# A change to a kernel

A Trainium2 kernel in raw Bass. Each change is traced through the code before it is run; then its result is given, and at the end why.

## The inputs

From the reference program:

~~~python
D_MODEL = 1024
BATCH = 1
SEQ = 512
DEPTH = 1
D_MIX = D_MODEL
D_REC = D_MIX // 2
D_ATT = D_MIX - D_REC
N_LRU_BLOCKS = 8
LRU_BLOCK = D_REC // N_LRU_BLOCKS
LRU_C = 8.0
CONV_WIDTH = 4
HEAD_DIM = 64
N_HEADS = D_ATT // HEAD_DIM
DILATED_PATTERNS = ((128, 1), (512, 4), (2048, 16))
ROPE_THETA = 10000.0
NORM_EPS = 1e-6
NEG_INF = -1e30
D_IN_PROJ = 2 * D_REC + 4 * D_ATT
SPLIT_IDX = (D_REC, 2 * D_REC, 2 * D_REC + D_ATT, 2 * D_REC + 2 * D_ATT, 2 * D_REC + 3 * D_ATT)
DEPTH_2 = 2
GRID_W = 64
CTX_LEN = 256
Q_BLOCK = 128
EPS = 1e-6
N_MOD = 6
A_HEADS = D_MODEL // 256
A_VDIM = 2 * HEAD_DIM
B_HEADS = D_MODEL // 128
B_KV_HEADS = B_HEADS // 4
B_GROUP = B_HEADS // B_KV_HEADS
A_Q = A_HEADS * 2 * HEAD_DIM
A_K = A_HEADS * 2 * HEAD_DIM
A_V = A_HEADS * A_VDIM
B_Q = B_HEADS * HEAD_DIM
B_K = B_KV_HEADS * HEAD_DIM
B_V = B_KV_HEADS * HEAD_DIM
EVEN_SPLITS = [A_Q, A_Q + A_K, A_Q + A_K + A_V, A_Q + A_K + A_V + B_Q, A_Q + A_K + A_V + B_Q + B_K]
MLA_NOPE = 64
def setup_inputs(seed=0):
    out = dict(first_inputs(seed))
    for name, value in second_inputs(seed + 1).items():
        if name != "x":
            out[name + "_2"] = value
    return out
def setup_inputs(seed=0):
    import zlib
    import numpy as np
    out = dict(_drawn_inputs(seed))
    spreads = {}
    factors = {'conv_b': 4.05,
     'b_rg_a': 8.0,
     'b_rg_x': 8.0,
     'b_ada_2': 4.578,
     'norm_mix_2': 3.808,
     'a_qk_norm_2': 6.244,
     'diff_lambda_2': 4.528,
     'a_subln_2': 2.972,
     'b_qk_norm_2': 8.0,
     'mla_q_norm_2': 8.0,
     'mla_kv_norm_2': 5.1,
     'mla_qk_norm_2': 8.0}
    for name, (base, spread) in spreads.items():
        noise = np.random.default_rng([zlib.crc32(name.encode()), seed]).standard_normal(out[name].shape)
        drawn = base * np.exp(spread * noise) if base else spread * noise
        out[name] = __import__('jax').numpy.asarray(drawn.astype(out[name].dtype))
    for name, factor in factors.items():
        out[name] = (out[name] * factor).astype(out[name].dtype)
    return out
~~~

## The kernel

This version passes the check below. Parts that the changes do not touch are left out, as marked.

~~~python
from contextlib import ExitStack
import numpy as np
import concourse.bass as bass
from concourse import mybir
ALU = mybir.AluOpType
ACT = mybir.ActivationFunctionType
F32 = mybir.dt.float32
FR = mybir.dt.float32r
I32 = mybir.dt.int32
U32 = mybir.dt.uint32
AX = mybir.AxisListType.X
D = 1024
# ... lines 13 to 35 left out
def constants():
    ident = np.eye(128, dtype=np.float32)
# ... lines 38 to 47 left out
    def grid(dim):
# ... lines 49 to 51 left out
        row, col = (t // 64).astype(np.float32), (t % 64).astype(np.float32)
# ... lines 53 to 55 left out
        both = np.stack([c_, s_], 1).astype(np.float32)
# ... lines 57 to 59 left out
class Counts:
    def __init__(self, nc, ctx, known):
        self.nc, self.ctx, self.known = nc, ctx, known
        self.sems, self.n, self.found, self.bank = {}, {}, {}, {}
# ... lines 64 to 67 left out
    def up(self, name, *key, by=1):
        n = self.n[name] = self.n.get(name, 0) + by
        self.found[(name, *key)] = n
        return self.sem(name), by
# ... lines 72 to 77 left out
class Engine:
    def __init__(self, name, engine, counts):
        self.name, self.e, self.c, self.seen = name, engine, counts, {}
    def up(self, name, *key, by=1):
        return self.c.up(name, *key, by=by)
    def read(self, *label):
        return self.c.sem(f"read{self.c.bank[label][0]}"), 1
    def bank_of(self, label):
        return self.c.bank[label][0]
    def wait_ge(self, name, *key):
        if name == "read":
            b, v = self.c.bank[key]
            name = f"read{b}"
        elif name == "full":
            name = f"full{self.c.bank[key][0]}"
            v = self.c.value(name, key)
        else:
            v = self.c.value(name, key)
        if self.seen.get(name, 0) < v:
            self.e.wait_ge(self.c.sem(name), v)
            self.seen[name] = v
class Banks:
    def __init__(self, engine, counts):
        self.e, self.c, self.n = engine, counts, {}
    def fill(self, b, *label):
        n = self.n.get(b, 0)
        if n and self.e.seen.get(f"read{b}", 0) < n:
            self.e.e.wait_ge(self.c.sem(f"read{b}"), n)
            self.e.seen[f"read{b}"] = n
        self.n[b] = n + 1
        self.c.bank[label] = (b, n + 1)
        return b
    def full(self, *label):
        return self.e.up(f"full{self.c.bank[label][0]}", *label)
def program(nc, T, out, known):
    ctx = ExitStack()
    with ctx:
        C = Counts(nc, ctx, known)
        v, s, g, pe, sp = nc.vector, nc.scalar, nc.gpsimd, nc.tensor, nc.sync
        V, S, G, P, Q = (Engine("V", v, C), Engine("S", s, C), Engine("G", g, C), Engine("P", pe, C),
                         Engine("Q", sp, C))
        K = Banks(P, C)
        arena = nc.sbuf_tensor("AR", [128, 207 * 256], F32)
        AR = arena.__enter__()
        arena.__exit__(None, None, None)
        RWX = [ctx.enter_context(nc.sbuf_tensor("RW3", [128, 4096], FR))]
        ctx.enter_context(nc.sbuf_tensor("gap0", [128, 71 * 256], F32))
        RX = ctx.enter_context(nc.sbuf_tensor("RX", [128, 3200], FR))
        RA = ctx.enter_context(nc.sbuf_tensor("RA", [128, 1664], FR))
        ctx.enter_context(nc.sbuf_tensor("gap1", [128, 40 * 256 - 4864], F32))
        RW = [ctx.enter_context(nc.sbuf_tensor(f"RW{i}", [128, 4096], FR)) for i in range(3)] + RWX
        PS = ctx.enter_context(nc.psum_tensor("PS", [128, 8, 512], F32))
        psf = PS[:].rearrange("p b n -> p (b n)")
        def bank(b):
            return PS[:, b, :]
        class Region:
            def __init__(self, kb, size):
                self.at, self.end = int(kb * 256), int((kb + size) * 256)
# ... lines 136 to 143 left out
        GB = [AR[:, (24 + 4 * i) * 256:(28 + 4 * i) * 256] for i in range(4)]
        MS = Region(40, 4)
        RB0, RB1 = (AR[:, (44 + 4 * i) * 256:(48 + 4 * i) * 256] for i in range(2))
        M = Region(52, 11)
        XN0, H0, F0 = 63 * 256, 87 * 256, 111 * 256
        SLOT = [AR[:, (175 + 16 * i) * 256:(191 + 16 * i) * 256] for i in range(2)]
        SLOT += [AR[:, (111 + 16 * i) * 256:(127 + 16 * i) * 256] for i in range(4)] + [AR[:, 16 * 256:32 * 256]]
        XN6 = AR[:, XN0:XN0 + 24 * 256].rearrange("p (j d) -> p j d", j=6)
# ... lines 152 to 163 left out
        ident, sel, mask, inv = M.take(128), M.take(384), M.take(512), M.take(32)
# ... lines 165 to 174 left out
        MC = {j: M.take(16).rearrange("p (k m) -> p k m", m=2) for j in (0, 1, 3, 4)}
        MG = {1: M.take(16).rearrange("p (k m) -> p k m", m=2), 4: M.take(16).rearrange("p (k m) -> p k m", m=2)}
# ... lines 177 to 245 left out
        def slot_freed(e, slot, key):
# ... lines 247 to 255 left out
            elif kind == "oute":
                e.wait_ge("full", "oute", key[1], 5)
            elif kind == "outo":
                e.wait_ge("full", "outo", key[1], 3)
# ... lines 260 to 266 stand in the diff
                e.wait_ge("used1", key)
        RS, SSQ = {}, {}
        def rstd_mem(tag, n, tmp=None):
            tmp = st(3 * n) if tmp is None else tmp
# ... lines 271 to 303 left out
                e.wait_ge("full", "adab", l, j, ada_groups(l, j)[-1][0], 1)
# ... lines 305 to 317 left out
        def pe_ada_mm(l, j, h, b, k0=0, k1=8):
# ... lines 319 to 400 left out
        NORM = {"n1": (X, XN6, 4, 0, -1, (0, 1)), "nc": (CX, XN6[:, 4:6, :], 2, 4, 0, (0, 1)),
# ... lines 402 to 438 left out
        def pe_hT(tag, behind=None):
# ... lines 440 to 458 left out
        def dve_hT(tag):
            sh, sc = MC[NORM[tag][5][0]], MG[NORM[tag][5][1]]
# ... lines 461 to 470 left out
        def act_hT(tag):
            sh, sc = MC[NORM[tag][5][0]], MG[NORM[tag][5][1]]
            mod_wait(S, tag)
            n = 0
            for c in range(8):
                for pi, (j0, nj, m_) in enumerate(HTP[tag]):
                    n += 1
                    if n % 2 == 0:
                        S.wait_ge("full", "hT", tag, c, pi)
                        s.activation(hT_of(tag)[:, c, 128 * j0:128 * (j0 + nj)],
                                     bank(S.bank_of(("hT", tag, c, pi)))[:, 0:128 * nj], ACT.Identity,
                                     bias=sh[:, c, m_:m_ + 1], scale=sc[:, c, m_:m_ + 1])\
# ... lines 483 to 490 stand in the diff
                rest, self.fill = list(fill), []
                for i in range(n):
# ... lines 493 to 498 stand in the diff
                        uses = qp_use[r_]
                        u["cell"] = QP[r_][len(uses) % 2]
                        u["cell_before"] = uses[-2] if len(uses) >= 2 else None
                        uses.append((tag, i))
        def pool_attn(A):
            for i, u in enumerate(A.units):
                r_ = u["row"]
                if u["cell_before"]:
                    G.wait_ge("full", "sc", *u["cell_before"])
# ... lines 508 to 543 stand in the diff
                    nn = u["nk"] // 128
                    b = K.fill(6 + (i // 2 if A.mixed else i) % 2, "pv", A.tag, i)
                    P.wait_ge("read", "tr", A.tag, i)
                    u["vready"](P)
                    ptc = A.Pt[i % len(A.Pt)]
                    for k in range(nn):
                        m = pe.matmul(bank(b)[:, 0:128], ptc[:, 128 * k:128 * k + 128], u["v"](k), start=(k == 0),
                                      stop=(k == nn - 1))
                    m.then_inc(*K.full("pv", A.tag, i))
                i = step - 4
# ... lines 554 to 556 left out
        def act_exp(A, i):
            u = A.units[i]
            nk, p0 = u["nk"], 2 * (i % 2)
            pc = A.Pb[i % len(A.Pb)]
            if i >= 4:
                if A.units[i - 4].get("skip"):
                    S.wait_ge("mix2", A.tag, i - 3)
# ... lines 564 to 570 stand in the diff
            ex.then_inc(*(S.up("exp", A.tag, i) if A.masked else S.read("sc", A.tag, i)))
        def act_attn(A, fill=None):
            n = len(A.units)
            for step in range(n + 4):
                i = step - 1
                if A.mixed and 0 <= i < n and A.units[i].get("mix"):
                    pc = A.Pb[i % len(A.Pb)]
                    S.wait_ge("mixr", A.tag, i)
                    S.wait_ge("read", "sc", A.tag, i)
                    s.activation(pc[:, 0:A.units[i]["nk"]], pc[:, 0:A.units[i]["nk"]], ACT.Copy,
                                 scale=A.rd[:, i % 8:i % 8 + 1]).then_inc(*S.up("mixs", A.tag, i))
                if step < n:
                    act_exp(A, step)
                i = step - 2
                if 0 <= i < n and i % 2 == 0 and not A.units[i].get("skip"):
                    nk = A.units[i]["nk"]
                    if i >= len(A.Pt):
                        S.wait_ge("full", "pv", A.tag, i - len(A.Pt))
                    S.wait_ge("full", "tr", A.tag, i)
                    s.copy(A.Pt[i % len(A.Pt)][:, 0:nk], psf[:, 2048:2048 + nk]).then_inc(*S.read("tr", A.tag, i))
                i = step - 4
                if 0 <= i < n:
                    for it in A.fill[i]:
                        fill(it)
        def dve_max(A, i):
            u = A.units[i]
            nk, p0 = u["nk"], 2 * (i % 2)
            nm = A.mx[:, i % 8:i % 8 + 1]
            sc_ = psf[:, 512 * p0:512 * p0 + nk]
            V.wait_ge("full", "sc", A.tag, i)
            if i >= 8:
                V.wait_ge("exp", A.tag, i - 8) if A.masked else V.wait_ge("read", "sc", A.tag, i - 8)
            if A.masked:
                if i >= 4:
                    V.wait_ge("full", "tr", A.tag, i - 4)
                v.tensor_tensor_reduce(out=A.Pb[i % len(A.Pb)][:, 0:nk], in0=sc_, in1=mask[:, u["moff"]:u["moff"] + nk],
                                       scale=1.0, scalar=-3e38, op0=ALU.add, op1=ALU.max, accum_out=nm)\
                    .then_inc(*V.read("sc", A.tag, i))
                V.wait_ge("read", "sc", A.tag, i)
                v.tensor_scalar(nm, nm, -1.0, None, ALU.mult).then_inc(*V.up("mx", A.tag, i))
            else:
                v.tensor_reduce(nm, sc_, AX, ALU.max, negate=True).then_inc(*V.up("mx", A.tag, i))
        def dve_mid(A, i):
            rd = A.rd[:, i % 8:i % 8 + 1]
# ... lines 615 to 620 left out
        def dve_attn(A, fill=None):
            n = len(A.units)
            for step in range(n + 4):
# ... lines 624 to 629 left out
                if odd:
                    nk = A.units[i]["nk"]
                    pc, p_ = A.Pb[i % len(A.Pb)], A.Pb[(i - 1) % len(A.Pb)]
# ... lines 633 to 638 left out
                if 0 <= i < n and i % 2 and not A.units[i].get("skip"):
                    nk = A.units[i]["nk"]
                    k = i - (len(A.Pt) if not A.mixed else 2 * len(A.Pt))
                    if not A.mixed and i >= len(A.Pt):
                        V.wait_ge("full", "pv", A.tag, i - len(A.Pt))
                    if A.mixed and i >= 2:
                        V.wait_ge("full", "pv", A.tag, i - 2)
                    V.wait_ge("full", "tr", A.tag, i)
                    v.tensor_copy(A.Pt[i % len(A.Pt)][:, 0:nk], psf[:, 2048:2048 + nk])\
                        .then_inc(*V.read("tr", A.tag, i))
                i = step - 3
                if 0 <= i < n and not A.units[i].get("skip"):
                    u = A.units[i]
                    b, vo, dv = V.bank_of(("pv", A.tag, i)), u.get("vo", 0), u["dv"]
                    V.wait_ge("full", "pv", A.tag, i)
                    if A.mixed:
                        v.tensor_copy(u["out"], bank(b)[:, vo:vo + dv]).then_inc(*V.read("pv", A.tag, i))
                    else:
                        V.wait_ge("rd", A.tag, i)
                        v.tensor_scalar(u["out"], bank(b)[:, vo:vo + dv], A.rd[:, i % 8:i % 8 + 1], None, ALU.mult)\
                            .then_inc(*V.read("pv", A.tag, i))
                i = step - 4
# ... lines 661 to 680 stand in the diff
                for j in range(nts):
                    b = K.fill(n % 4, key, h, j)
                    n += 1
                    for c in range(8):
                        m = pe.matmul(bank(b), OT[:, c, 128 * j:128 * j + 128], w[:, c, :], start=(c == 0),
# ... lines 686 to 692 stand in the diff
                    dst = OT[:, c, 128 * j0:128 * (j0 + nj)]
                    if scale_blk is not None and c < 4:
                        s.activation(dst, src, ACT.Copy, scale=scale_blk).then_inc(*S.read("ot", key, k))
                    else:
# ... lines 697 to 703 stand in the diff
                    dst = OT[:, c, 128 * j0:128 * (j0 + nj)]
                    if scale_blk is not None and c < 4:
                        v.tensor_scalar(dst, src, scale_blk, None, ALU.mult).then_inc(*V.read("ot", key, k))
                    else:
                        v.tensor_copy(dst, src).then_inc(*V.read("ot", key, k))
# ... lines 709 to 711 left out
            for h in range(2):
                for j in range(nts):
                    gi = GB[1] if j < 4 else GB[2]
# ... lines 715 to 720 left out
        def pool_outproj(key, tmps):
            n = 0
            for h in range(2):
                for j in range(OUTP[key]):
                    dst = XALL[:, j, 512 * h:512 * h + 512]
                    G.wait_ge("read", key, h, j)
# ... lines 727 to 1075 left out
        units = []
# ... lines 1077 to 1085 left out
        fills = [("lru", i) for i in range(5)] + fine(-1, 2) + [("silu_gb", j) for j in range(4)]
# ... lines 1087 to 1220 left out
                v.scalar_tensor_tensor(mixb[:, j, :], mixb[:, j, :], RS["mix"][1][:, j:j + 1], GB[0], ALU.mult,
                                       ALU.mult).then_inc(*V.up("x1", j, 0))
# ... lines 1223 to 1225 left out
        QK = AR[:, F0:F0 + 14 * 768].rearrange("p (b t) -> p b t", b=14)
        VV = AR[:, F0 + 10752:F0 + 14592].rearrange("p (j n) -> p j n", j=6)
# ... lines 1228 to 1255 left out
        def dve_swap_mul(dst, src, tab, nh, q_, name, *key):
            dv = dst.rearrange("p (h r e f) -> p h r e f", h=nh, r=2, e=2)
# ... lines 1258 to 1268 left out
        behind = [(1, 4), (1, 5)]
# ... lines 1270 to 1338 left out
        def dve_even():
            for kind, *ij in EVEN:
                if kind == "hT":
                    dve_hT("ne")
                elif kind == "hn":
# ... lines 1344 to 1347 left out
                    r_ = RS[("h", i, j)][1]
# ... lines 1349 to 1369 left out
                    else:
                        t = v.tensor_tensor(heads(U_), heads(A_),
                                            gq4[:, tset, :].unsqueeze(1).broadcast_to([128, nh, 64]), ALU.mult)
# ... lines 1373 to 1378 left out
        def QK_ready(e):
            e.wait_ge("read", "hturn", *HTS[-1])
            e.wait_ge("read", "hturn", *HTS[-2])
        def VV_ready(e):
            e.wait_ge("vvb", 5)
# ... lines 1384 to 1389 stand in the diff
            for h in range(4):
                for c in range(2):
                    units.append(dict(q=QK[64 * c:64 * c + 64, h, 128 * j:128 * j + 128], k=QK[:, 4 + h, k0:k0 + nk],
                                      row=c, nk=nk, dv=128, ready=QK_ready, vready=VV_ready,
                                      v=lambda k, h=h, k0=k0: VV[:, k0 // 128 + k, 128 * h:128 * h + 128],
                                      out=O6[:, j, 128 * h:128 * h + 128], skip=(c == 0), mix=(c == 1)))
        ATA = Attn("ea", units, Pb4, PTb)
        units = []
        for j in range(6):
            k0, nk = (0, 768) if j < 4 else (512, 256)
            for h in range(8):
# ... lines 1401 to 1410 stand in the diff
        sq = AR[:, H0 + 4608:H0 + 5120]
        def pe_fillB(it):
            pass
        def act_fillB(it):
            if it[0] == "sq":
                j = it[1]
                S.wait_ge("read", "pv", "ea", 45)
                S.wait_ge("read", "pv", "ea", 47)
                if j:
                    S.wait_ge("sub", j - 1)
                s.activation(sq, O6[:, j, 0:512], ACT.Square).then_inc(*S.up("subsq", j))
            if it[0] == "rstd":
                act_rstd("sub")
        def dve_fillB(it):
# ... lines 1425 to 1433 left out
            if it[0] == "mul":
                j = it[1]
                o3 = O6[:, j, 0:512].rearrange("p (h f) -> p h f", f=128)
                V.wait_ge("rs", "sub")
                v.tensor_tensor(o3, o3, RS["sub"][1][:, 4 * j:4 * j + 4].unsqueeze(2).broadcast_to([128, 4, 128]),
# ... lines 1439 to 1449 stand in the diff
        MLAST = {0: "oute", 1: "outo"}
        XDRAM = {0: T["x_rows"], 1: out.rearrange("a t d -> (a t) d")}
# ... lines 1452 to 1455 left out
        PIECE_AT = {l: {p: i for i, p in enumerate(PIECES[l])} for l in range(2)}
        lt, tk = AR[0:16, H0 + 768:H0 + 1536], AR[0:48, H0:H0 + 512]
        vals, idxu = AR[0:48, H0 + 512:H0 + 576], AR[0:48, H0 + 576:H0 + 640].bitcast(U32)
        idxf = AR[0:48, H0 + 640:H0 + 704]
        def dims(l):
            return (6, 96, 96) if l == 0 else (4, 64, 128)
        def moe_mem(l):
            R = dims(l)[1]
# ... lines 1464 to 1475 left out
        def raw_half(key, hf):
            w = weight(key)
            nk = w.shape[1] // 2
# ... lines 1479 to 1494 left out
        def pe_topk(l):
            nts = dims(l)[0]
# ... lines 1497 to 1523 left out
        def dve_topk(l):
            nts = dims(l)[0]
# ... lines 1526 to 1566 left out
        def act_aff(l):
            nts = dims(l)[0]
# ... lines 1569 to 1618 left out
        def pe_experts(l):
            nts, R, Mc = dims(l)
            xs, yo, ac, xF, aF, XT = moe_mem(l)
            nb_ = 0
            def use(key, outs, op):
                for hf in range(2):
                    i = PIECE_AT[l][(key, hf)]
                    k0 = 4 * key[3] + 2 * hf
# ... lines 1627 to 1719 left out
        def dve_experts(l):
            nts, R, Mc = dims(l)
# ... lines 1722 to 1774 left out
        def pe_experts1():
            xs = moe_mem(1)[0]
            nb_ = 0
            for kind, e, h in moe_order():
# ... lines 1779 to 1792 left out
                else:
# ... lines 1794 to 1802 left out
                    for c in range(4):
                        op = aF1[e % 2][:, c, 64 * h:64 * h + 64] if kind == "down" else xF1[e % 2][:, 4 * h + c, :]
                        for q_ in range(2):
                            m = pe.matmul(bank(b)[64 * q_:64 * q_ + 64, :], op, w[:, c, 512 * q_:512 * q_ + 512],
                                          start=(h == 0 and c == 0), stop=(h == 1 and c == 3),
                                          tile_position=(0, 64 * q_))
# ... lines 1809 to 1857 left out
        def pool_experts(l):
            nts, R, Mc = dims(l)
            xs, yo, ac, xF, aF, XT = moe_mem(l)
            def gather(e):
# ... lines 1862 to 1865 left out
                g.indirect_dma_start(xs[e % 3], None, T["h_rows"],
                                     bass.IndirectOffsetOnAxis(ap=IDX[0:R, e:e + 1], axis=0))\
                    .then_inc(*G.up(f"gath{e % 3}", l, e, by=16))
            def scatter(e):
                if l == 0:
                    G.wait_ge("read", "down", l, e, 0)
                    G.wait_ge("read", "down", l, e, 1)
                else:
                    G.wait_ge("read", "down1", e)
                G.wait_ge("xw", l)
                if e:
                    G.wait_ge("scat", l, e - 1)
                g.indirect_dma_start(XDRAM[l], bass.IndirectOffsetOnAxis(ap=IDX[0:R, e:e + 1], axis=0), yo[e % 2], None,
                                     compute_op=ALU.add).then_inc(*G.up("scat", l, e, by=16))
            G.wait_ge("read", MLAST[l], 1, OUTP[MLAST[l]] - 1)
# ... lines 1881 to 1886 left out
        def act_moe(l):
            tag = f"m{l}"
            if l:
                S.wait_ge("full", "route", 0, 0)
# ... lines 1891 to 1897 stand in the diff
            s.preload_act_table_set("exp_and_others")
            act_experts1() if l else act_experts(l)
        def dve_moe(l):
            tag = f"m{l}"
            res_wait(V, MLAST[l])
# ... lines 1903 to 1922 left out
        def sp_moe(l):
            nts = dims(l)[0]
# ... lines 1925 to 2004 left out
        def dve_odd():
# ... lines 2006 to 2035 left out
            for i, (j0, nj) in enumerate(((0, 4), (4, 2))):
                V.wait_ge("full", "ck", i)
                v.tensor_scalar(ckT[:, 128 * j0:128 * (j0 + nj)], bank(6 + i)[:, 0:128 * nj], col("mla_kv_norm_2"), None,
                                ALU.mult).then_inc(*V.read("ck", i))
        STM = [(AR[:, o_:o_ + 512], AR[:, p_:p_ + 384], AR[:, p_ + 384:p_ + 512], AR[:, p_ + 512:p_ + 544])
               for o_, p_ in ((XN0 + 4096, XN0 + 4608), (H0 + 4608, H0 + 5120), (F0 + 15808, XN0 + 5152))]
        UP = [(j, False) for j in range(6)] + [(j, True) for j in range(4)]
        def up_free(e, gi, k):
            n = 10 * gi + k - 3
            if n >= 0:
                e.wait_ge("full", "ut", n // 10, n % 10)
            else:
                e.wait_ge("full", "ck", 1)
# ... lines 2049 to 2055 stand in the diff
                b = K.fill(6, "ut", gi, k)
                P.wait_ge("upU", gi, k)
                if not UP[k][1]:
                    P.wait_ge("upk", gi, k)
                U_ = STM[(10 * gi + k) % 3][1]
                for h in range(4):
                    m = pe.transpose(bank(b)[0:96, 128 * h:128 * h + 128], U_[:, 96 * h:96 * h + 96], ident)
                m.then_inc(*K.full("ut", gi, k))
            if i < 10:
                j, isq = UP[i]
                b = K.fill(7, "up", gi, i)
                if isq:
                    weight_wait(P, ("qup",))
                    w = weight(("qup",))
                    for c in range(2):
                        P.wait_ge("read", "cq", c)
                    for c in range(2):
                        m = pe.matmul(bank(b)[:, 0:384], cqT[:, c, 128 * j:128 * j + 128],
                                      w[:, c, 384 * gi:384 * gi + 384], start=(c == 0), stop=(c == 1))
                else:
                    weight_wait(P, ("kvup",))
                    w = weight(("kvup",))
                    for c in range(2):
                        P.wait_ge("read", "ck", c)
                    m = pe.matmul(bank(b), ckT[:, 128 * j:128 * j + 128], w[:, 0, 512 * gi:512 * gi + 512], start=True,
                                  stop=True)
                m.then_inc(*K.full("up", gi, i))
        def act_up(gi, i):
            if 0 <= i - 3 < 10:
                k = i - 3
                j, isq = UP[k]
                grp_free(S, gi)
                S.wait_ge("full", "ut", gi, k)
                s.copy(GRP[gi % 2][0 if isq else 1][:, :, 128 * j:128 * j + 128],
                       bank(6)[0:96, :].rearrange("p (h t) -> p h t", h=4)).then_inc(*S.read("ut", gi, k))
            if i < 10:
                j, isq = UP[i]
                A_, U_, W_, q_ = STM[(10 * gi + i) % 3]
                up_free(S, gi, i)
                S.wait_ge("full", "up", gi, i)
                if isq:
                    s.copy(A_[:, 0:384], bank(7)[:, 0:384]).then_inc(*S.up("upA", gi, i))
                    s.activation(U_, bank(7)[:, 0:384], ACT.Square).then_inc(*S.read("up", gi, i))
                else:
                    s.copy(A_, bank(7)).then_inc(*S.up("upA", gi, i))
                    s.activation(U_[:, 0:256].rearrange("p (h f) -> p h f", h=4),
                                 bank(7).rearrange("p (h f) -> p h f", h=4)[:, :, 0:64], ACT.Square)\
                        .then_inc(*S.read("up", gi, i))
            if 0 <= i - 1 < 10:
                k = i - 1
                n_ = 8 if UP[k][1] else 4
                q_ = STM[(10 * gi + k) % 3][3]
                S.wait_ge("upa", gi, k)
                s.activation(q_[:, 8 + n_:8 + 2 * n_], q_[:, 8:8 + n_], ACT.Ln).then_inc(*S.up("upy"))
                S.wait_ge("upy")
                s.activation(q_[:, 8 + n_:8 + 2 * n_], q_[:, 8 + n_:8 + 2 * n_], ACT.Exp, scale=-0.5)\
                    .then_inc(*S.up("upy", gi, k))
        def dve_up(gi, i):
# ... lines 2114 to 2168 left out
        def pool_up(gi, i):
            k = i - 1
            if 0 <= k < 10 and not UP[k][1]:
                j = UP[k][0]
                A_, U_, W_, q_ = STM[(10 * gi + k) % 3]
                grp_free(G, gi)
                G.wait_ge("read", "up", gi, k)
                g.tensor_copy(GRP[gi % 2][2][:, j, :].rearrange("p (h f) -> p h f", h=4),
                              A_.rearrange("p (h f) -> p h f", h=4)[:, :, 64:128]).then_inc(*G.up("upv", gi, j))
                G.wait_ge("kr", 5)
# ... lines 2179 to 2201 stand in the diff
            pe_bcols()
            pe_ada(-1, 0, 7)
            pe_ada(-1, 1, 6)
# ... lines 2205 to 2209 left out
            pe_attn(AT1, pe_fill1)
            pe_ybT()
            pe_wout()
# ... lines 2213 to 2219 stand in the diff
            pe_ada(1, 2, 7)
            pe_hT("no")
# ... lines 2222 to 2232 stand in the diff
            dve_bcols()
            dve_ada(-1, 0)
            dve_ada(-1, 1)
# ... lines 2236 to 2245 left out
            dve_attn(AT1, dve_fill1)
# ... lines 2247 to 2252 left out
            dve_tables()
            dve_even()
            V.wait_ge("full", "even", 4, 5)
# ... lines 2256 to 2262 stand in the diff
            dve_moe(0)
            dve_ada(1, 1)
            V.wait_ge("xr", 0)
            dve_norm("no")
            dve_ada(1, 2)
            dve_hT("no")
            dve_tables_odd()
# ... lines 2270 to 2279 stand in the diff
            act_loads()
            s.preload_act_table_set("natural_log_exp_and_others")
            act_silu()
# ... lines 2283 to 2292 left out
            act_attn(AT1, act_fill1)
# ... lines 2294 to 2297 left out
            act_rstd("mix")
            s.preload_act_table_set("natural_log_exp_and_others")
            act_grid()
            S.wait_ge("x1", 3)
            act_norm("ne")
            act_even()
# ... lines 2304 to 2310 stand in the diff
            s.preload_act_table_set("natural_log_exp_and_others")
            S.wait_ge("xr", 0)
            act_norm("no")
            act_hT("no")
            act_gmt()
# ... lines 2316 to 2325 stand in the diff
            g.memset(WAX, 0.0).then_inc(*G.up("wax0", 0))
            g.memset(sl, 0.0).then_inc(*G.up("slz"))
            g.memset(sl2, 0.0).then_inc(*G.up("slz", 0))
# ... lines 2329 to 2340 stand in the diff
            for i, (key, src) in enumerate(LOADS):
                slot, no, (k, n) = LOAD_AT[key]
                if i == 1:
                    sp_loads()
                    Q.wait_ge("d0", "x")
# ... lines 2346 to 2351 left out
                if key == ("ada", 1, 2, 1):
                    Q.wait_ge("scat", 0, 15)
                    sp.dma_start(XALL, T["x_rows"].rearrange("(j p) d -> p j d", p=128))\
                        .then_inc(*Q.up("xr", 0, by=16))
                if slot == 2 and key[0:2] in (("ada", 0), ("ada", 1)) or key[0:2] in (("gate", 0), ("up", 0)):
                    Q.wait_ge("full", "oute", 1, 5)
# ... lines 2358 to 2364 stand in the diff
                sp.dma_start(dst if len(src.shape) == 2 else dst.rearrange("p (c n) -> p c n", c=k), src).then_inc(*Q.up(f"w{slot}", key, by=16))
            Q.wait_ge("scat", 1, 15)
        tensor()
# ... lines 2368 to 2398 left out
~~~

## The check

Each version is built for the chip and then run in the instruction-level simulator with its race detector on. The run must end, and the outputs must be finite and agree with the reference within bounds. A version can fail by a data race, a semaphore race, a deadlock, NaN or inf, wrong values, a read of memory that it has not written, or a refusal by the build. The simulator fills memory that was never written with NaN and refuses most reads of bytes that still belong to an earlier tile.

## Change 1, to the kernel above

~~~diff
--- before.py
+++ after.py
@@ -260,7 +260,7 @@
             elif kind == "odd":
                 e.wait_ge("full", "odd", 5)
             elif kind in ("qup", "kvup"):
-                e.wait_ge("full", "pv", "o3", 15)
+                e.wait_ge("full", "up", 3, 9)
             elif key[1] == 0:
                 e.wait_ge("split", key, 1)
             else:
@@ -483,8 +483,9 @@
                             .then_inc(*S.read("hT", tag, c, pi))
         qp_use = [[], []]
         class Attn:
-            def __init__(self, tag, units, Pb, Pt, masked=False, fill=()):
+            def __init__(self, tag, units, Pb, Pt, masked=False, fill=(), fills=None, Rb=None):
                 self.tag, self.units, self.Pb, self.Pt, self.masked = tag, units, Pb, Pt, masked
+                self.Rb = Rb
                 self.mx, self.den, self.rd = st(16), st(8), st(8)
                 self.mixed = bool(units[-1].get("mix"))
                 n = len(units)
@@ -493,6 +494,8 @@
                     k = -(-len(rest) // (n - i))
                     self.fill.append(rest[:k])
                     rest = rest[k:]
+                if fills is not None:
+                    self.fill = [fills.get(i, []) for i in range(n)]
                 for i, u in enumerate(units):
                     r_ = u.get("row")
                     if r_ is not None:
@@ -508,36 +511,40 @@
                 u["ready"](G)
                 G.wait_ge("qz", 0)
                 g.tensor_copy(u["cell"][64 * r_:64 * r_ + 64, :], u["q"]).then_inc(*G.up("qp", A.tag, i))
+        def pe_scores(A, i):
+            u = A.units[i]
+            p0, nk = 2 * (i % 2), u["nk"]
+            K.fill(p0, "sc", A.tag, i)
+            if nk > 512:
+                K.fill(p0 + 1, "sc2", A.tag, i)
+                K.n[p0 + 1] -= 1
+            u["ready"](P)
+            if u.get("row") is not None:
+                P.wait_ge("qp", A.tag, i)
+            q = u["cell"] if u.get("row") is not None else u["q"]
+            for a in range(0, nk, 512):
+                e_ = min(nk, a + 512)
+                m = pe.matmul(PS[:, p0 + a // 512, 0:e_ - a], q, u["k"][:, a:e_], start=True, stop=True)
+            m.then_inc(*K.full("sc", A.tag, i))
+        def pe_turn_p(A, i):
+            pc = A.Pb[i % len(A.Pb)]
+            K.fill(4, "tr", A.tag, i)
+            if A.units[i].get("mix"):
+                P.wait_ge("mix2", A.tag, i)
+            else:
+                P.wait_ge("exp", A.tag, i) if A.masked else P.wait_ge("read", "sc", A.tag, i)
+            for k in range(A.units[i]["nk"] // 128):
+                m = pe.transpose(PS[:, 4 + k // 4, 128 * (k % 4):128 * (k % 4) + 128],
+                                 pc[:, 128 * k:128 * k + 128], ident)
+            m.then_inc(*K.full("tr", A.tag, i))
         def pe_attn(A, fill=None):
             n = len(A.units)
             for step in range(n + 4):
                 if step < n:
-                    i, u = step, A.units[step]
-                    p0, nk = 2 * (i % 2), u["nk"]
-                    K.fill(p0, "sc", A.tag, i)
-                    if nk > 512:
-                        K.fill(p0 + 1, "sc2", A.tag, i)
-                        K.n[p0 + 1] -= 1
-                    u["ready"](P)
-                    if u.get("row") is not None:
-                        P.wait_ge("qp", A.tag, i)
-                    q = u["cell"] if u.get("row") is not None else u["q"]
-                    for a in range(0, nk, 512):
-                        e_ = min(nk, a + 512)
-                        m = pe.matmul(PS[:, p0 + a // 512, 0:e_ - a], q, u["k"][:, a:e_], start=True, stop=True)
-                    m.then_inc(*K.full("sc", A.tag, i))
+                    pe_scores(A, step)
                 i = step - 2
                 if 0 <= i < n and not A.units[i].get("skip"):
-                    pc = A.Pb[i % len(A.Pb)]
-                    K.fill(4, "tr", A.tag, i)
-                    if A.units[i].get("mix"):
-                        P.wait_ge("mix2", A.tag, i)
-                    else:
-                        P.wait_ge("exp", A.tag, i) if A.masked else P.wait_ge("read", "sc", A.tag, i)
-                    for k in range(A.units[i]["nk"] // 128):
-                        m = pe.transpose(PS[:, 4 + k // 4, 128 * (k % 4):128 * (k % 4) + 128],
-                                         pc[:, 128 * k:128 * k + 128], ident)
-                    m.then_inc(*K.full("tr", A.tag, i))
+                    pe_turn_p(A, i)
                 i = step - 3
                 if 0 <= i < n and not A.units[i].get("skip"):
                     u = A.units[i]
@@ -564,7 +571,7 @@
                 else:
                     S.wait_ge("full", "tr", A.tag, i - 4)
             if i >= 8:
-                S.wait_ge("rd", A.tag, i - 8)
+                S.wait_ge("rd", A.tag, i - 8 + (i % 2 == 0 and A.Rb is not None))
             S.wait_ge("mx", A.tag, i)
             ex = s.activation(pc[:, 0:nk], pc[:, 0:nk] if A.masked else psf[:, 512 * p0:512 * p0 + nk], ACT.Exp,
                               bias=A.mx[:, i % 8:i % 8 + 1], accum_out=A.den[:, i % 8:i % 8 + 1])
@@ -661,20 +668,120 @@
                 if 0 <= i < n:
                     for it in A.fill[i]:
                         fill(it)
+        def pool_pairs(A, fill=None):
+            n = len(A.units)
+            for step in range(n + 4):
+                if step < n and A.units[step].get("row") is not None:
+                    u = A.units[step]
+                    r_ = u["row"]
+                    if u["cell_before"]:
+                        G.wait_ge("full", "sc", *u["cell_before"])
+                    u["ready"](G)
+                    G.wait_ge("qz", 0)
+                    g.tensor_copy(u["cell"][64 * r_:64 * r_ + 64, :], u["q"]).then_inc(*G.up("qp", A.tag, step))
+                i = step - 2
+                if i % 2 and 0 <= i < n:
+                    G.wait_ge("rd", A.tag, i)
+                    if i >= 4:
+                        G.wait_ge("full", "pv", A.tag, i - 4)
+                    g.tensor_copy(A.Rb[i // 2 % 2].rearrange("p (r f) -> p r f", r=2),
+                                  A.rd[:, (i - 1) % 8:(i - 1) % 8 + 2].unsqueeze(2).broadcast_to([128, 2, 64]))\
+                        .then_inc(*G.up("rb", A.tag, i))
+                i = step - 4
+                if 0 <= i < n:
+                    for it in A.fill[i]:
+                        fill(it)
+        def pe_pairs(A, fill=None):
+            n = len(A.units)
+            for step in range(n + 4):
+                if step < n:
+                    pe_scores(A, step)
+                i = step - 2
+                if 0 <= i < n:
+                    pe_turn_p(A, i)
+                i = step - 3
+                if i % 2 and 0 <= i < n:
+                    nn = A.units[i]["nk"] // 128
+                    b = K.fill(6 + i // 2 % 2, "pv", A.tag, i)
+                    P.wait_ge("rb", A.tag, i)
+                    P.wait_ge("read", "tr", A.tag, i)
+                    A.units[i]["vready"](P)
+                    pe.transpose(bank(b)[:, 128:256], A.Rb[i // 2 % 2], ident)
+                    for k in range(nn):
+                        for r_ in range(2):
+                            u = A.units[i - 1 + r_]
+                            ptc = A.Pt[(i - 1 + r_) % len(A.Pt)]
+                            m = pe.matmul(bank(b)[64 * r_:64 * r_ + 64, 0:128], u["v"](k),
+                                          ptc[:, 128 * k:128 * k + 128], start=(k == 0), stop=(k == nn - 1),
+                                          tile_position=(0, 64 * r_))
+                    m.then_inc(*K.full("pv", A.tag, i))
+                i = step - 4
+                if 0 <= i < n:
+                    for it in A.fill[i]:
+                        fill(it)
+        def pt_free(e, A, i):
+            k = i - len(A.Pt)
+            if k >= 0:
+                e.wait_ge("full", "pv", A.tag, k + 1 - k % 2)
+        def act_pairs(A, fill=None):
+            n = len(A.units)
+            for step in range(n + 4):
+                i = step - 2
+                if i % 2 and 0 <= i < n:
+                    nk = A.units[i]["nk"]
+                    pt_free(S, A, i)
+                    S.wait_ge("full", "tr", A.tag, i)
+                    s.copy(A.Pt[i % len(A.Pt)][:, 0:nk], psf[:, 2048:2048 + nk]).then_inc(*S.read("tr", A.tag, i))
+                if step < n:
+                    act_exp(A, step)
+                i = step - 4
+                if 0 <= i < n:
+                    for it in A.fill[i]:
+                        fill(it)
+        def dve_pairs(A, fill=None):
+            n = len(A.units)
+            for step in range(n + 4):
+                if step < n:
+                    dve_max(A, step)
+                i = step - 1
+                if i % 2 and 0 <= i < n:
+                    a = (i - 1) % 8
+                    V.wait_ge("read", "sc", A.tag, i - 1)
+                    V.wait_ge("read", "sc", A.tag, i)
+                    if i >= 8:
+                        V.wait_ge("rb", A.tag, i - 8)
+                    v.reciprocal(A.rd[:, a:a + 2], A.den[:, a:a + 2]).then_inc(*V.up("rd", A.tag, i))
+                i = step - 2
+                if i % 2 == 0 and 0 <= i < n:
+                    nk = A.units[i]["nk"]
+                    pt_free(V, A, i)
+                    V.wait_ge("full", "tr", A.tag, i)
+                    v.tensor_copy(A.Pt[i % len(A.Pt)][:, 0:nk], psf[:, 2048:2048 + nk])\
+                        .then_inc(*V.read("tr", A.tag, i))
+                i = step - 4
+                if i % 2 and 0 <= i < n:
+                    b = V.bank_of(("pv", A.tag, i))
+                    V.wait_ge("full", "pv", A.tag, i)
+                    v.tensor_tensor(A.units[i]["out"], bank(b)[:, 0:128], bank(b)[:, 128:256], ALU.mult)\
+                        .then_inc(*V.read("pv", A.tag, i))
+                if 0 <= i < n:
+                    for it in A.fill[i]:
+                        fill(it)
         OUTP = {"oute": 6, "outo": 4}
-        def ot_parts(nts):
-            return [(c, j0, nj) for c in range(8) for (j0, nj) in ([(0, 4), (4, 2)] if nts == 6 else [(0, 4)])]
+        def ot_parts(key):
+            return [(c, j0, nj) for c in range(4) for (j0, nj) in ((0, 4), (4, 2))] if key == "oute" else []
         def pe_outproj(key, O, OT):
             nts = OUTP[key]
-            for k, (c, j0, nj) in enumerate(ot_parts(nts)):
+            for k, (c, j0, nj) in enumerate(ot_parts(key)):
                 b = K.fill(4 + k % 2, "ot", key, k)
                 for j in range(nj):
                     m = pe.transpose(bank(b)[:, 128 * j:128 * j + 128], O[:, j0 + j, 128 * c:128 * c + 128], ident)
                 m.then_inc(*K.full("ot", key, k))
             n = 0
-            k = len(ot_parts(nts))
-            P.wait_ge("read", "ot", key, k - 1)
-            P.wait_ge("read", "ot", key, k - 2)
+            k = len(ot_parts(key))
+            if k:
+                P.wait_ge("read", "ot", key, k - 1)
+                P.wait_ge("read", "ot", key, k - 2)
             for h in range(2):
                 weight_wait(P, (key, h))
                 w = weight((key, h))
@@ -686,7 +793,7 @@
                                       stop=(c == 7))
                     m.then_inc(*K.full(key, h, j))
         def act_outproj(key, OT, scale_blk):
-            for k, (c, j0, nj) in enumerate(ot_parts(OUTP[key])):
+            for k, (c, j0, nj) in enumerate(ot_parts(key)):
                 if k % 2 == 0:
                     S.wait_ge("full", "ot", key, k)
                     src = bank(S.bank_of(("ot", key, k)))[:, 0:128 * nj]
@@ -697,7 +804,7 @@
                         s.copy(dst, src).then_inc(*S.read("ot", key, k))
         def dve_outproj(key, OT, scale_blk, tmps, l):
             nts = OUTP[key]
-            for k, (c, j0, nj) in enumerate(ot_parts(nts)):
+            for k, (c, j0, nj) in enumerate(ot_parts(key)):
                 if k % 2:
                     V.wait_ge("full", "ot", key, k)
                     src = bank(V.bank_of(("ot", key, k)))[:, 0:128 * nj]
@@ -1384,6 +1491,9 @@
         O6 = XN6
         Pb4 = [AR[:, H0 + 768 * i:H0 + 768 * i + 768] for i in range(4)]
         PTb = [AR[:, H0 + 3072 + 768 * i:H0 + 3840 + 768 * i] for i in range(2)]
+        PT3 = PTb + [GB[0][:, 0:768]]
+        RbA = [GB[0][:, 768 + 128 * i:896 + 128 * i] for i in range(2)]
+        OT = AR[:, F0:F0 + 6144].rearrange("p (c t) -> p c t", c=8)
         units = []
         for j in range(6):
             k0, nk = (0, 768) if j < 4 else (512, 256)
@@ -1401,10 +1511,10 @@
                 r = h % 2
                 kb_ = 12 if h // 4 == r else 13
                 units.append(dict(q=QK[64 * r:64 * r + 64, 8 + h // 2, 128 * j:128 * j + 128],
-                                  k=QK[:, kb_, k0:k0 + nk], row=r, vo=64 * (h // 4), nk=nk, dv=64, ready=QK_ready,
-                                  vready=VV_ready, v=lambda k, k0=k0: VV[:, k0 // 128 + k, 512:640],
-                                  out=O6[:, j, 512 + 64 * h:576 + 64 * h]))
-        ATB = Attn("eb", units, Pb4, PTb,
+                                  k=QK[:, kb_, k0:k0 + nk], row=r, nk=nk, ready=QK_ready, vready=VV_ready,
+                                  v=lambda k, h=h, k0=k0: VV[:, k0 // 128 + k, 512 + 64 * (h // 4):576 + 64 * (h // 4)],
+                                  out=OT[:, 4 + h // 2, 128 * j:128 * j + 128]))
+        ATB = Attn("eb", units, Pb4, PT3, Rb=RbA,
                    fill=[("sq", j) for j in range(6)] + [("rstd",)] + [("mul", j) for j in range(6)])
         ssA, gsc = st(24), st(1)
         rstd_mem("sub", 24)
@@ -1439,11 +1549,10 @@
                                 ALU.mult).then_inc(*V.up("subo", j))
         def dve_gsc():
             v.tensor_scalar(gsc, col("a_subln_2"), 1.0 - LAM0, None, ALU.mult).then_inc(*V.up("gsc", 0))
-        OT = AR[:, F0:F0 + 6144].rearrange("p (c t) -> p c t", c=8)
         tmps = [AR[:, H0 + 512 * i:H0 + 512 * i + 512] for i in range(2)]
         def pe_oute():
             P.wait_ge("subo", 5)
-            P.wait_ge("read", "pv", "eb", 46)
+            P.wait_ge("read", "pv", "eb", 45)
             P.wait_ge("read", "pv", "eb", 47)
             pe_outproj("oute", O6, OT)
         norm_mem("m0")
@@ -1891,7 +2000,6 @@
                 S.wait_ge("full", "route", 0, 1)
             s.dma_start(wrt.rearrange("p (h c) e -> p h (c e)", h=2), T["w_router_2"][l].rearrange("(h p c) e -> p h (c e)", h=2, c=4)).then_inc(*S.up("rt", l, by=16))
             res_wait(S, MLAST[l])
-            S.wait_ge("full", "ot", MLAST[l], len(ot_parts(OUTP[MLAST[l]])) - 1)
             act_norm(tag)
             act_hT(tag)
             act_aff(l)
@@ -2049,7 +2157,7 @@
                 e.wait_ge("full", "odd", 5)
         def grp_free(e, gi):
             if gi >= 2:
-                e.wait_ge("full", "pv", f"o{gi - 2}", 15)
+                e.wait_ge("full", "pv", "o", 16 * (gi - 2) + 15)
         def pe_up(gi, i):
             if 0 <= i - 3 < 10:
                 k = i - 3
@@ -2179,23 +2287,24 @@
                 G.wait_ge("upr", gi, k)
                 g.tensor_copy(U_.rearrange("p (h f) -> p h f", h=4)[:, :, 64:96],
                               krn[:, j, :].unsqueeze(1).broadcast_to([128, 4, 32])).then_inc(*G.up("upk", gi, k))
-        O4 = XN6
-        OT4 = AR[:, F0:F0 + 4096].rearrange("p (c t) -> p c t", c=8)
-        ATO = []
+        OT4 = AR[:, XN0:XN0 + 4096].rearrange("p (c t) -> p c t", c=8)
+        units, fills = [], {}
         for gi in range(4):
             def ready(e, gi=gi):
                 e.wait_ge("read", "ut", gi, 9)
             def vready(e, gi=gi):
                 e.wait_ge("upv", gi, 5)
             qTg, kTg, Vg = GRP[gi % 2]
-            units = []
-            for hh in range(4):
+            for hp in range(2):
                 for j in range(4):
-                    units.append(dict(q=qTg[:, hh, 128 * j:128 * j + 128], k=kTg[:, hh, :], nk=768, dv=64,
-                                      vo=64 * (hh % 2), ready=ready, vready=vready,
-                                      v=lambda k, hh=hh, Vg=Vg: Vg[:, k, 128 * (hh // 2):128 * (hh // 2) + 128],
-                                      out=O4[:, j, 256 * gi + 64 * hh:256 * gi + 64 * hh + 64]))
-            ATO.append(Attn(f"o{gi}", units, Pb4, PTb, fill=[("up", gi + 1, i) for i in range(13)] if gi < 3 else []))
+                    for hh in (2 * hp, 2 * hp + 1):
+                        units.append(dict(q=qTg[:, hh, 128 * j:128 * j + 128], k=kTg[:, hh, :], nk=768, ready=ready,
+                                          vready=vready, v=lambda k, hh=hh, Vg=Vg: Vg[:, k, 64 * hh:64 * hh + 64],
+                                          out=OT4[:, 2 * gi + hp, 128 * j:128 * j + 128]))
+            if gi < 3:
+                for i in range(13):
+                    fills.setdefault(16 * gi + i * 11 // 13, []).append(("up", gi + 1, i))
+        ATO = Attn("o", units, Pb4, PT3, fills=fills, Rb=RbA)
         norm_mem("m1")
         def tensor():
             pe_cols()
@@ -2213,7 +2322,7 @@
             pe_hT("nc")
             pe_even()
             pe_attn(ATA)
-            pe_attn(ATB, pe_fillB)
+            pe_pairs(ATB, pe_fillB)
             pe_oute()
             pe_moe(0)
             pe_ada(1, 1, 6)
@@ -2222,11 +2331,10 @@
             pe_odd()
             for i in range(13):
                 pe_up(0, i)
-            for gi in range(4):
-                pe_attn(ATO[gi], lambda it: pe_up(it[1], it[2]))
-            P.wait_ge("read", "pv", "o3", 14)
-            P.wait_ge("read", "pv", "o3", 15)
-            pe_outproj("outo", O4, OT4)
+            pe_pairs(ATO, lambda it: pe_up(it[1], it[2]))
+            P.wait_ge("read", "pv", "o", 61)
+            P.wait_ge("read", "pv", "o", 63)
+            pe_outproj("outo", None, OT4)
             pe_moe(1)
         def vector():
             dve_silu()
@@ -2256,7 +2364,7 @@
             V.wait_ge("full", "hturn", *HTS[-1])
             dve_attn(ATA)
             V.wait_ge("full", "pv", "ea", 47)
-            dve_attn(ATB, dve_fillB)
+            dve_pairs(ATB, dve_fillB)
             dve_gsc()
             V.wait_ge("gsc", 0)
             dve_outproj("oute", OT, gsc, tmps, 0)
@@ -2270,10 +2378,7 @@
             dve_odd()
             for i in range(13):
                 dve_up(0, i)
-            for gi in range(4):
-                if gi:
-                    V.wait_ge("full", "pv", f"o{gi - 1}", 15)
-                dve_attn(ATO[gi], lambda it: dve_up(it[1], it[2]))
+            dve_pairs(ATO, lambda it: dve_up(it[1], it[2]))
             dve_outproj("outo", OT4, None, tmps, 1)
             dve_moe(1)
         def scalar():
@@ -2304,7 +2409,7 @@
             S.wait_ge("full", "even", 4, 5)
             act_attn(ATA)
             S.wait_ge("full", "pv", "ea", 47)
-            act_attn(ATB, act_fillB)
+            act_pairs(ATB, act_fillB)
             S.wait_ge("gsc", 0)
             act_outproj("oute", OT, gsc)
             act_moe(0)
@@ -2316,10 +2421,7 @@
             act_odd()
             for i in range(13):
                 act_up(0, i)
-            for gi in range(4):
-                if gi:
-                    S.wait_ge("full", "pv", f"o{gi - 1}", 15)
-                act_attn(ATO[gi], lambda it: act_up(it[1], it[2]))
+            act_pairs(ATO, lambda it: act_up(it[1], it[2]))
             act_outproj("outo", OT4, None)
             act_moe(1)
         def gpsimd():
@@ -2329,12 +2431,12 @@
             g.memset(RB0, 0.0).then_inc(*G.up("rb0", 0))
             pool_attn(AT1)
             pool_attn(ATA)
-            pool_attn(ATB)
+            pool_pairs(ATB, lambda it: None)
             pool_outproj("oute", tmps)
             pool_experts(0)
-            for gi in range(4):
-                for i in range(13):
-                    pool_up(gi, i)
+            for i in range(13):
+                pool_up(0, i)
+            pool_pairs(ATO, lambda it: pool_up(it[1], it[2]))
             pool_outproj("outo", tmps)
             pool_experts(1)
         def sync():
@@ -2358,7 +2460,7 @@
                 if slot == 6:
                     Q.wait_ge("xw", 0)
                 if slot >= 2 and key[0:3] == ("ada", 1, 5) or key[0:2] in (("gate", 1), ("up", 1)):
-                    Q.wait_ge("full", "outo", 1, 3)
+                    Q.wait_ge("full", "pv", "o", 63)
                 if no:
                     slot_freed(Q, slot, users[slot][no - 1])
                 dst = SLOT[slot][:, 0:k * n]
~~~

### Trace

1. The diff in order.
 - `slot_freed`: qup/kvup slots now wait on `full up 3 9`.
 - `Attn`: gains `fills` (unit to items) and `Rb`.
 - `pe_scores`, `pe_turn_p`: the old bodies factored out, banks 0-3 and 4-5.
 - `act_exp`: the `rd` index is rounded to the odd unit of the pair.
 - `pool_pairs`, `pe_pairs`, `act_pairs`, `dve_pairs`: two units share one pv bank, 6 or 7. New semaphore `rb`; `rd` and `pv` labels exist for odd units only.
 - `ot_parts`: only c 0-3 of "oute", nothing for "outo".
 - `PT3`, `RbA`: use GB[0]. `OT` is defined earlier, and ATB writes into it.
 - One `full ot` wait dropped in `act_moe`; `grp_free` relabelled.
 - `OT4`: moves to XN0. The four ATO passes become one of 64 units, with up fills placed by `16 * gi + i * 11 // 13`.
 - Callers, and the last sync wait, now `full pv o 63`.

2. `rd` index: is an even label ever asked for? `dve_pairs` raises `rd` for odd i only. In `act_exp`, i=8 gives 8-8+1=1 and i=9 gives 1; i=62 gives 55 and i=63 gives 55. For ATA, `Rb` is None and the added term is 0. All labels exist, and both den columns of a pair are read before exp rewrites them.

3. `GB[0][:, 0:768]` plus two blocks of 128 from 768 ends at 1024, exactly the 4 KiB of GB[0]. The printed reader of GB[0] is the `x1` step, and ACT has `S.wait_ge("x1", 3)` before the even layer. SLOT[6] covers 16-32 KiB and so holds GB[0] too; who uses it during ATO stands in left-out lines.

4. Does OT overwrite live QK? OT is F0 to F0+6144, that is QK blocks 0-7. ATB writes c=4..7, blocks 4-7, which are the ATA keys; ATB reads blocks 8-13. V passes `full pv ea 47` first, so those keys are dead. For "o", OT4 takes 4096 floats from XN0, and the STM pieces begin at XN0+4096. They are disjoint.

5. Pair matmul shapes: `u["v"](k)` is [128, 64] and the Pt block [128, 128], so each output is [64, 128] at partition 0 or 64, with `tile_position=(0, 64 * r_)`. The Rb transpose fills columns 128:256 first. By the Trainium skill's PSUM page, a `first_mm` clears bits, not data, over the bank on the quadrants written. The two halves are different quadrants, and the transposed data stays. The layout is sound.

6. The normalising multiply is `v.tensor_tensor(A.units[i]["out"], bank(b)[:, 0:128], bank(b)[:, 128:256], ALU.mult)`, with both tensor inputs in PSUM. The PSUM page of the Trainium skill says VectorE may take at most one tensor input from there, and that the second reads as zeros with no error reported. That would put zeros in OT. The same page describes no refusal, so whether the build or the simulator objects is not shown. This is a fault, with its form open.

7. Pt reuse with three buffers: ACT for i=5 waits `pv` of 2+1=3; DVE for i=4 waits k=1, `pv 1`. PE issues pv 3 at step 6, and ACT copies unit 5 at step 7. No cycle there. `rb` for i waits `rd i` (V step i+1) and `pv i-4`; Pool does it at step i+2 and PE uses it at step i+3. Without fills the pipeline moves.

8. Banks 6 and 7 are shared with the up fills: `K.fill(6, "ut", gi, k)`, `K.fill(7, "up", gi, i)` and `K.fill(6 + i // 2 % 2, "pv", A.tag, i)`. `Banks.fill` waits until `read{b}` reaches the number of all earlier fills of that bank. Who reads pv, and when? In `dve_pairs` the read is under `i = step - 4`, so pv i is read at V step i+4. PE fills pv i at step i+3 and runs `A.fill[step - 4]` in that same step, after the pv.

9. First trips of ATO. The items for gi=1 fall on units: i=0,1 to 0; i=2 to 1; i=3 to 33//13=2; i=4 to 3.
 - PE step 4: pv 1 in bank 6+0=6, then `pe_up(1,0)` and `pe_up(1,1)` fill only bank 7. Their previous occupants are up fills that ACT reads in `act_up`. This step passes.
 - PE step 5: no pv, as 5-3=2 is even. `pe_up(1,2)` fills bank 7 after the read of up 1,1.
 - PE step 6: scores 6, turn 4, then pv 3 in bank 6+3//2%2 = 7. Next comes `pe_up(1,3)`: ut k=0 in bank 6 waits for the read of pv 1, due at V step 5. Then `K.fill(7, "up", 1, 3)` waits for `read7` to count pv 3.

10. Can V read pv 3 while PE stands there? The read is at V step 7. V step 7 starts with `dve_max(A, 7)`, which holds `V.wait_ge("full", "sc", A.tag, 7)`. That is raised by `pe_scores(A, 7)`, the first thing in PE step 7, behind the blocked fill of step 6 on the same queue. So PE waits for `read7` from V, and V waits for `full2` of sc 7 from PE.

11. Does some line break the cycle? Could another increment satisfy `read7`? Each fill of bank 7 has one read, and the count includes pv 3, whose only read is the V multiply; ACT's `S.read("up", ...)` incs belong to earlier up fills already counted. Could `seen` skip the wait? It holds only lower counts. Could sc 7 be issued earlier? `pe_scores` is called only at its own step. The replaced code differed here: `dve_attn` read pv under `i = step - 3`, ahead of the fills and in the same step number, so V needed no later scores. The cycle is closed by printed lines and does not depend on the hidden body of `dve_up`.

12. ATB's fills are safe from this: `pe_fillB` is `pass`, so no foreign fill enters banks 6 and 7. `grp_free` for gi=2 wants pv 15, issued at PE step 18 before the fills of step 20; that label exists and is early enough. The sync wait on pv 63 comes later than the block.

13. Ranking. The PSUM pair of step 6 would spoil values that are judged only after a finished run, unless the build refuses it, which nothing printed shows. The cycle at PE step 6 and V step 7 of ATO is met on every schedule and stops the run. The forecast is a deadlock in the odd layer's attention.

Verdict before the run: it deadlocks (chance of passing: 4 in 100).

### Result

The version was refused by the build.

~~~text
AssertionError: tensor_tensor: in0 and in1 cannot both be in PSUM; an instruction reads at most one non-scalar input from PSUM (copy one to SBUF first)
  line 2495, in kernel: known = program(count, T, out, None)
  line 2470, in program: vector()
  line 2367, in vector: dve_pairs(ATB, dve_fillB)
  line 765, in dve_pairs: v.tensor_tensor(A.units[i]["out"], bank(b)[:, 0:128], bank(b)[:, 128:256], ALU.mult)\
~~~

## Trying a fix

Step 6 found this: line 765, reached from `dve_pairs(ATB, dve_fillB)` at 2367, gives `tensor_tensor` `in0` and `in1` from PSUM. One factor must reach SBUF first; `out` serves without new memory. Steps 8 to 11's cycle is still there, so the pair is read at `step - 3`.

~~~diff
--- before.py
+++ after.py
@@ -759,10 +759,13 @@
                     v.tensor_copy(A.Pt[i % len(A.Pt)][:, 0:nk], psf[:, 2048:2048 + nk])\
                         .then_inc(*V.read("tr", A.tag, i))
-                i = step - 4
+                i = step - 3
                 if i % 2 and 0 <= i < n:
                     b = V.bank_of(("pv", A.tag, i))
+                    o_ = A.units[i]["out"]
                     V.wait_ge("full", "pv", A.tag, i)
-                    v.tensor_tensor(A.units[i]["out"], bank(b)[:, 0:128], bank(b)[:, 128:256], ALU.mult)\
-                        .then_inc(*V.read("pv", A.tag, i))
+                    v.tensor_copy(o_, bank(b)[:, 0:128]).then_inc(*V.up("pvs", A.tag, i))
+                    V.wait_ge("pvs", A.tag, i)
+                    v.tensor_tensor(o_, o_, bank(b)[:, 128:256], ALU.mult).then_inc(*V.read("pv", A.tag, i))
+                i = step - 4
                 if 0 <= i < n:
                     for it in A.fill[i]:
~~~

The multiply now has one PSUM input, and `pvs` orders it behind the copy. At `step - 3` V needs only scores, turns and pv that PE issues ahead of that step's fills, so `read6` and `read7` can rise and the cycle opens. The patch adds one semaphore. The main risk lies in left-out lines: who uses `SLOT[6]` over `GB[0]` during ATO, what `dve_up` waits for, and whether `res_wait` covers the dropped wait. Chance of passing: 72 in 100.

The patched version failed with a data race.

~~~text
RaceCondition: Serialization hazard (Pool instruction with Q7 core 0 reading SBUF partitions 64-79 then Pool instruction with Q7 core 4 reading SBUF partitions 64-79): the earlier instruction is Pool instruction #92 and engine Pool is only synchronized with Pool instructions through #91 when the current instruction issues; two Q7 cores both reading, or both writing, the same 16 SBUF partitions at the same time can corrupt data and hang the Pool engine (seen on trn2 hardware). Make the Pool engine wait for the earlier instruction's completion before it issues the current one.
Earlier instruction:
I-16871 :  PL TensorCopy wait:S[s_full2]>=57 out=[dt.float32@AR_set+3407140:[[52992, 64], [1, 128]]] in=[dt.float32@AR_set+3426816:[[52992, 64], [1, 128]]]  update:S[s_qp]++1
Current instruction:
[cut]
~~~

### A second try, on top of the first

The build now accepts the multiply, so the first fault is gone and another that it hid shows; the run does not show whether ATO's cycle is cured. The earlier instruction reads at 3426816 = 64 * 52992 + 35328, which is `F0` + 9 * 768 in partition 64: the `qp` copy of eb unit 3, Pool #92. Its core 0 has partitions 64-79. The text of the current instruction is cut, but next in `pool_pairs` at step 3 comes the `rb` copy of unit 1 from partition 0, whose core 4 has them. The change put these copies side by side without a wait for Pool itself. A repair must wait for `qp` before `rb`, and for the last `rb` before a row 1 `qp`: at an odd step `full sc` of unit `step - 4` does not cover `rb` of `step - 4`.

~~~diff
--- before.py
+++ after.py
@@ -679,7 +679,11 @@
                     u["ready"](G)
                     G.wait_ge("qz", 0)
+                    if r_ and step >= 5:
+                        G.wait_ge("rb", A.tag, step - 4)
                     g.tensor_copy(u["cell"][64 * r_:64 * r_ + 64, :], u["q"]).then_inc(*G.up("qp", A.tag, step))
                 i = step - 2
                 if i % 2 and 0 <= i < n:
+                    if step < n and A.units[step].get("row") is not None:
+                        G.wait_ge("qp", A.tag, step)
                     G.wait_ge("rd", A.tag, i)
                     if i >= 4:
~~~

Both waits are for Pool copies already issued on the same queue, so they add no cycle. The last row 1 copy, unit 47, is waited for at step 47, before `rb` of 45; ATO has no row copies, and its printed Pool copies start at partition 0. No semaphore is added. The run stopped early in ATB, so the left-out users of `SLOT[6]`, the waits in `dve_up` and the dropped wait in `act_moe` remain untried. Chance of passing: 72 in 100.

The patched version passed the check.

The pass confirms the two added Pool waits and a run free of ATO's cycle, though the move to `step - 3` was never tested alone; the patched version was not run on a chip. The patch cures the faults and gives up the overlap of neighbouring Pool copies and the single multiply of a pair. The left-out lines that the tries named as risks brought no failure in this run.

## Why change 1 failed

The rule is that one `tensor_tensor` reads at most one non-scalar input from PSUM; the Trainium skill's PSUM page gives the same limit for VectorE. Before the change the multiply took one tensor from PSUM and `A.rd[:, i % 8:i % 8 + 1]` as its scalar, so it kept the rule.

The second fault has its own rule: the Q7 cores of a Pool compute instruction are counted from the operand's start partition. Two instructions that start at different partitions can put two cores on the same 16 partitions; where the two cores both read or both write them, the instructions need a wait or an explicit drain between them. In `pool_attn` the `qp` copies of row 0 cover partitions 0 to 63 and those of row 1 cover 64 to 127, so their cores never met. The `rb` copies start at 0 and span all 128.

On a chip. The build refuses this version, so no program exists and nothing reaches a chip.

The trace in hindsight. Step 6 quoted the refused line and the rule that it breaks, then left the "form open" because "the same page describes no refusal". Step 13 ranked it below the deadlock because it "would spoil values that are judged only after a finished run, unless the build refuses it". The operands alone break the rule, and both slices come from `bank(b)`, so the printed line was enough to reckon with a refusal, which comes before any run.

The cycle of steps 8 to 11 was never reached by a run. Its arithmetic holds: pv 3 lies in bank 7, `pe_up(1, 3)` falls on unit 2, and V reads pv 3 only after `dve_max(A, 7)`. The patched version reads pv 3 at V step 6, ahead of that call.

Step 7 followed the `rb` semaphores between engines but did not compare the start partitions of neighbouring Pool copies. That left the race of `qp` against `rb` unseen.

To carry over. When a change gives a VectorE instruction its operands, check where its inputs lie: outside the instruction pairs that the PSUM page exempts, two non-scalar inputs from PSUM break the one-PSUM-input rule. Rank such an operand fault as a build refusal, ahead of any fault that needs a run. When it puts a new Pool compute instruction beside another with no wait between them, compare their start partitions and the partitions they share too.
